# A change to a kernel

A Trainium2 kernel in raw Bass. Each change is traced through the code before it is run; then its result is given, and at the end why.

## The inputs

From the reference program:

~~~python
D_MODEL = 1024
BATCH = 1
SEQ = 256
DEPTH = 2
GRID_W = 64
CTX_LEN = 256
A_WIDTH = D_MODEL // 4
A_GROUPS = 4
A_GDIM = A_WIDTH // A_GROUPS
CHUNK = 128
B_HEAD_DIM = 64
B_HEADS = (D_MODEL // 2) // B_HEAD_DIM
B_KV_HEADS = B_HEADS // 4
B_WIDTH = B_HEADS * B_HEAD_DIM
WINDOW = 128
BLOCK = 128
C_V_DIM = 64
C_QK_DIM = C_V_DIM // 2
C_HEADS = (D_MODEL // 4) // C_V_DIM
C_WIDTH = C_HEADS * C_V_DIM
Q_BLOCK = 128
MIX_WIDTH = A_WIDTH + B_WIDTH + C_WIDTH
PROJ_SIZES = (2 * A_WIDTH, B_WIDTH, B_KV_HEADS * B_HEAD_DIM, B_KV_HEADS * B_HEAD_DIM,
              C_HEADS * 2 * C_QK_DIM, C_HEADS * 2 * C_QK_DIM, C_WIDTH)
PROJ_WIDTH = sum(PROJ_SIZES)
D_FF = 256 * ((8 * D_MODEL // 3 + 255) // 256)
CONV_W = 3
ROPE_BASE = 10000.0
EPS = 1e-6
N_MIXERS = 2
N_HEADS = 8
KV_HEADS = 2
GROUP = N_HEADS // KV_HEADS
HEAD_DIM = D_MODEL // N_HEADS
Q_DIM = N_HEADS * HEAD_DIM
KV_DIM = KV_HEADS * HEAD_DIM
AXIS_DIM = HEAD_DIM // 2
AXIS_PAIRS = AXIS_DIM // 2
D_FF_2 = 2816
def setup_inputs(seed=0):
    out = dict(first_inputs(seed))
    for name, value in second_inputs(seed + 1).items():
        if name != "x":
            out[name + "_2"] = value
    return out
def setup_inputs(seed=0):
    import zlib
    import numpy as np
    out = dict(_drawn_inputs(seed))
    spreads = {}
    factors = {'b_ada': 3.798,
     'norm1_g': 8.0,
     'norm2_g': 8.0,
     'a_bs': 8.0,
     'b_qnorm': 8.0,
     'b_knorm': 8.0,
     'b_sink': 8.0,
     'c_qnorm': 8.0,
     'c_knorm': 8.0,
     'c_lam': 8.0,
     'c_subln': 56.928,
     'conv_b': 8.0,
     'g_pre_mix_2': 3.428,
     'g_post_mix_2': 21.528,
     'g_post_ffn_2': 23.712,
     'g_q_2': 21.843,
     'g_k_2': 23.475,
     'b_pool_2': 64.0,
     'pool_scale_2': 29.264,
     'conv_b_2': 28.447,
     'b_mod_2': 3.312,
     'g_pre_ffn_2': 7.162}
    for name, (base, spread) in spreads.items():
        noise = np.random.default_rng([zlib.crc32(name.encode()), seed]).standard_normal(out[name].shape)
        drawn = base * np.exp(spread * noise) if base else spread * noise
        out[name] = __import__('jax').numpy.asarray(drawn.astype(out[name].dtype))
    for name, factor in factors.items():
        out[name] = (out[name] * factor).astype(out[name].dtype)
    return out
~~~

## The kernel

This version passes the check below. Parts that the changes do not touch are left out, as marked.

~~~python
import math
from contextlib import ExitStack
import numpy as np
import concourse.bass as bass
from concourse import mybir
F32, F32R, BF16 = mybir.dt.float32, mybir.dt.float32r, mybir.dt.bfloat16
ALU = mybir.AluOpType
ACT = mybir.ActivationFunctionType
AX = mybir.AxisListType
P = 128
D = 1024
KT = D // P
SEQ = 256
D_FF = 2816
FT = D_FF // P
EPS = 1e-6
NLAYER = 4
IS_L = [True, True, False, False]
TN = [512, 512, 512, 256]
TT = [512, 256, 256, 256]
LAM_INIT = [0.8 - 0.6 * math.exp(-0.3 * i) for i in range(2)]
NEG = -float(2 ** 100)
NPROJ = [16, 16, 12, 4]
NOUT = [8, 8, 8, 0]
NUP = 2 * FT
DOWN_KT = [6, 5, 6, 5]
NDOWN = 4 * KT
LAYER_BLOCKS = [NPROJ[l] + NOUT[l] + NUP + NDOWN for l in range(NLAYER)]
BASE = [sum(LAYER_BLOCKS[:l]) for l in range(NLAYER + 1)]
OUT0 = [BASE[l] + NPROJ[l] for l in range(NLAYER)]
UP0 = [OUT0[l] + NOUT[l] for l in range(NLAYER)]
DOWN0 = [UP0[l] + NUP for l in range(NLAYER)]
TPROJ = [17, 16, 12, 8]
# ... lines 34 to 43 left out
ROUNDS = [(0, "n1"), (0, "n2"), (1, "n1"), (1, "n2"), (2, "n1"), (2, "p1"), (2, "n2"), (2, "p2"),
          (3, "n1"), (3, "p1"), (3, "n2"), (3, "p2")]
ROUND = {k: i for i, k in enumerate(ROUNDS)}
# ... lines 47 to 68 left out
CCOL = {}
# ... lines 70 to 76 left out
NUNIT = [64, 32, 16, 0]
NITEM = [48, 24, 16, 0]
NGROUP = [8, 4, 4, 0]
# ... lines 80 to 87 left out
def stat_cols(l):
# ... lines 89 to 91 left out
    for n in names:
        kind, nh, nt, _ = qk_kind(l, n)
# ... lines 94 to 98 left out
def build(nc, A):
    ctx = ExitStack()
    with ctx:
# ... lines 102 to 115 left out
        HH = sb("HH", [P, KT, 512], F32R)
        HL = sb("HL", [P, KT, 512], F32R)
        RAW = [sb(f"RAW{s}", [P, 8, P]) for s in range(4)]
        WHI, WLO = sb("WHI", [P, 4, 8, P], F32R), sb("WLO", [P, 4, 8, P], F32R)
# ... lines 120 to 129 left out
        CST = sb("CST", [P, NCST])
# ... lines 131 to 139 left out
        w0 = top[0]
# ... lines 141 to 183 left out
        banks = [ctx.enter_context(nc.psum_tensor(f"B{i}", [P, 512], F32)) for i in range(8)]
        GB, MODP, STAT, RB = banks[4], banks[5], banks[6], banks[7]
        def sem(name):
            return ctx.enter_context(nc.semaphore(name))
# ... lines 188 to 190 left out
        hi_done, lo_done, blk_used, drained = sem("hi_done"), sem("lo_done"), sem("blk_used"), sem("drained")
# ... lines 192 to 202 left out
        nt_ready, nh_ready, nl_ready, resid = sem("nt_ready"), sem("nh_ready"), sem("nl_ready"), sem("resid")
        affine, tap0, silu_done, prod, mid_hi, mid_lo = (sem("affine"), sem("tap0"), sem("silu_done"), sem("prod"),
                                                         sem("mid_hi"), sem("mid_lo"))
# ... lines 206 to 210 left out
        sc_mm, nm_done, p_done, pd_done, pt_mm, pt_ev, pv_mm = (sem("sc_mm"), sem("nm_done"), sem("p_done"),
# ... lines 212 to 215 left out
        mt_mm, m_hi, m_lo, stored = sem("mt_mm"), sem("m_hi"), sem("m_lo"), sem("stored")
        a_lo, tile_mm, acc_sq, acc_done = sem("a_lo"), sem("tile_mm"), sem("acc_sq"), sem("acc_done")
# ... lines 218 to 223 left out
        ident = CST[:, CCOL["ident"]:CCOL["ident"] + P]
        epsc = cst("eps")
        def mod(l, part, kt, cond=0):
# ... lines 227 to 232 left out
        def loop(eng, n, body, peel=False):
            if peel:
                body(0, False)
            with eng.Fori(1 if peel else 0, n - 1, 1) as i:
                body(i, False)
            body(n - 1, True)
# ... lines 239 to 287 left out
        ITEMS = [items(l) for l in range(3)]
        SCALE = {"b": 64 ** -0.5, "c": 32 ** -0.5, "s": 128 ** -0.5}
        SBANK = [banks[0], banks[1], banks[4]]
        OBANK = [banks[6], banks[7]]
        mt_base = [0, 8, 12]
# ... lines 293 to 353 left out
        def _(sp):
# ... lines 355 to 360 left out
            def load(n4, s, src, kts):
                if not (isinstance(n4, int) and n4 == 0):
                    sp.wait_ge(lo_done, 4 * n4 - 3 + s)
                sp.dma_start(RAW[s][:, 0:kts, :].rearrange("p a b -> p (a b)"), src).then_inc(raw_ready[s], 16)
            for l in range(NLAYER):
# ... lines 366 to 386 left out
                with sp.Fori(0, KT, 1) as m:
                    for s in range(4):
                        k0 = sum(DOWN_KT[:s])
                        load(DOWN0[l] // 4 + m, s,
                             A["wdn"][bass.ds((KT * l + m) * P, P), k0 * P:(k0 + DOWN_KT[s]) * P], DOWN_KT[s])
# ... lines 392 to 396 left out
        def _(gp):
            gp.dma_start(LP[:].rearrange("p a b c -> p (a b c)"), A["lam"]).then_inc(lam_in, 16)
            def unit(g, kt):
                u, row = unit_index(g, kt), (8 * (g - 1) + kt) * P
                if unit_before(u) is not None:
                    gp.wait_ge(gw_used, unit_before(u) + 1)
                gp.dma_start(GW[HOME[u]][:].rearrange("p a b -> p (a b)"), A["wmod1"][row:row + P, :]
                             ).then_inc(gw_ready[HOME[u]], 16)
            def fetch(g, n, to, ready):
                row = (8 * (g - 1) + n // 2) * P
                gp.dma_start(to.rearrange("p a b -> p (a b)"),
                             A["wmod1"][row:row + P, 1024 * (n % 2):1024 * (n % 2) + 1024]).then_inc(ready, 16)
            def weigh(g):
# ... lines 410 to 414 left out
                for n in range(16):
                    win = WIN[g][n % 2][:]
                    gp.wait_ge(win_ready[n % 2], 16 * (8 * w + n // 2 + 1))
                    for v, r in enumerate(WEIGHED[g]):
# ... lines 419 to 421 left out
                        if n < 2:
                            gp.tensor_scalar(acc, win, c, None, ALU.mult).then_inc(weighed, 1)
                            continue
                        if k:
                            gp.wait_ge(weighed, k)
                        gp.tensor_scalar(WTMP[g], win, c, None, ALU.mult).then_inc(w_mul, 1)
                        gp.wait_ge(w_mul, k + 1 - 2 * nv - 4 * w)
                        gp.tensor_tensor(acc, acc, WTMP[g], ALU.add).then_inc(weighed, 1)
                    gp.wait_ge(weighed, done + nv * (n + 1))
                    if n + 2 < 16:
                        fetch(g, n + 2, win, win_ready[n % 2])
            def tables(l):
                if l:
                    gp.wait_ge(blk_used, BASE[l])
                if IS_L[l]:
                    gp.dma_start(TAB[:], A["tab_l"]).then_inc(tab_in[l], 16)
                    gp.dma_start(WST[:].rearrange("p a b -> p (a b)"), A["ws"][P * l:P * l + P, :]).then_inc(
                        tab_in[l], 16)
                    gp.dma_start(BS[:].rearrange("p a b -> p (a b)"), A["bs"][P * l:P * l + P, :]).then_inc(
                        tab_in[l], 16)
                elif l == 2:
                    gp.dma_start(TAB[:, 0:640], A["tab_s"]).then_inc(tab_in[l], 16)
                else:
                    gp.dma_start(CNT[:].rearrange("p a b -> p (a b)"), A["cnt"]).then_inc(tab_in[l], 16)
            def spread(l, q):
                col, _, _ = scols[l]
                _, nh, nt, _ = qk_kind(l, qk_names[l][q])
                c = 120 + col[qk_names[l][q]]
                k = total([9, 9, 10], l) + q
                gp.wait_ge(qrr, k + 1)
                if q >= 2:
                    gp.wait_ge(qrb, k - 1)
                gp.tensor_copy(RE[:, q % 2, 0:nt * P].rearrange("p (a b) -> p a b", b=P // nh),
                               SM[:, c:c + nt * nh].unsqueeze(2).broadcast_to((P, nt * nh, P // nh))
                               ).then_inc(qre, 1)
            def pads(l, q):
                gp.wait_ge(qrope, total([9, 9, 10], l) + q + 1)
                for j in range(2 if q == 0 else 4):
                    m = cst("half", j) if q == 0 else cst("strip", j)
                    k = j if q == 0 else 2 + 4 * (q - 1) + j
                    gp.tensor_scalar(KP[:, k, :], QK[:, q, :], m, None, ALU.mult).then_inc(keys_ready, 1)
            def proj(l):
                for i in range(NSLOT[l]):
# ... lines 465 to 468 left out
                    root, _, rot = lagged(l, i)
                    if root is not None:
                        spread(l, root)
                    if rot is not None and rot < 3 and IS_L[l]:
                        pads(l, rot)
            gp.wait_ge(cst_in, 32)
            gp.wait_ge(mw_ready[3], 16)
            tables(0)
            unit(1, 0)
# ... lines 478 to 485 stand in the diff
                if n >= 6:
                    gp.wait_ge(weighed_v, n - 5)
                fetch(4 + n // 16, n % 16, WINV[n % 6][:], winv_ready[n % 6])
            tables(1)
            proj(1)
            gp.wait_ge(blk_used, OUT0[1])
            gp.wait_ge(weighed_v, 32)
            weigh(6)
            gp.dma_start(X[:, :, 256:512], A["ctx2"].rearrange("p (k t) -> p k t", k=KT)).then_inc(ctx2_in, 16)
# ... lines 495 to 513 stand in the diff
            for kt in range(1, 8):
                unit(11, kt)
        @block.scalar
        def _(act):
            act_f = nc.scalar.activation
            def hi_split(n4, s, kts):
                act.wait_ge(raw_ready[s], 16 * n4 + 16)
                if not (isinstance(n4, int) and n4 == 0):
                    act.wait_ge(blk_used, 4 * n4 - 3 + s)
                act_f(WH[s][:, 0:kts, :], RAW[s][:, 0:kts, :], ACT.Copy).then_inc(hi_done, 1)
# ... lines 524 to 526 left out
            def row_out(g):
                if isinstance(g, int) and g == 0:
# ... lines 529 to 542 left out
            def late_squares(key, c):
                l, which = key
                r = ROUND[key]
                if which[0] == "p":
                    act.wait_ge(drained, TBASE[l] + 2 * c + 2)
                else:
                    act.wait_ge(resid, 8 * (POST[l - 1, "p2"] if which == "n1" else POST[l, "p1"]) + 2 * c + 2)
# ... lines 550 to 553 left out
            def roots(key):
                l, which = key
                r = ROUND[key]
                nt = (TN[l] if which == "n1" else TT[l]) // P
# ... lines 558 to 560 left out
                act_f(RS[:, 0:nt], STAT[:, 0:nt], ACT.Sqrt, scale=1.0 / D, bias=epsc).then_inc(rs_ready, 1)
            def norm_hi(key):
                l, which = key
                t = TN[l] if which == "n1" else TT[l]
                part = 0 if which == "n1" else 3
                base = norm_count[ROUND[key]]
                if key == (1, "n1"):
                    row_out(4)
                elif key == (2, "n1"):
                    act.wait_ge(gw_used, unit_index(7, 3) + 1)
                for kt in range(KT):
                    act.wait_ge(nt_ready, base + kt + 1)
                    for s in range(segs[t]):
                        if key == (3, "n1"):
                            act_f(PW[0][:, kt, 8:264], NORM[t][:, kt % 4, :], ACT.Identity, bias=mod(l, part, kt, 0))
                        out = HG[:, kt, :] if key == (3, "n1") else HH[:, kt, 256 * s:256 * s + 256]
# ... lines 577 to 579 left out
            def norm(key):
# ... lines 581 to 585 left out
                if key != (0, "n1"):
# ... lines 587 to 594 left out
            def tile_squares(l, which, m, a, bank):
                r, t = norm_after(l, which)
                if l == 1 and which == "down" and isinstance(m, int):
                    act.wait_ge(ctx2_in, 16)
                first = isinstance(m, int) and m == 0
# ... lines 600 to 602 left out
                if not IS_L[l]:
                    act_f(out, bank[:, 0:t], ACT.Square).then_inc(acc_sq, 1)
# ... lines 605 to 611 left out
            def proj(l):
                col, _, _ = scols[l]
                nq = total([9, 9, 10], l)
                part = PART0[l]
                for i in range(NSLOT[l]):
                    if i < TPROJ[l]:
                        T = TILES[l][i]
                        name, n, bank = T["name"], BASE[l] + T["b"], banks[i % 3]
                        t = proj_tokens(l, name)
                        if T["last"]:
                            act.wait_ge(blk_used, n + T["blocks"])
# ... lines 623 to 625 left out
                        if name in qk_names[l]:
# ... lines 627 to 629 left out
                            act_f(SQ[:, i % 2, 0:t], bank[:, 0:t], ACT.Square).then_inc(qsq, 1)
                            act_f(out, bank[:, 0:t], ACT.Copy).then_inc(drained, 1)
                        elif name[:2] == "au":
                            act_f(AU[:, int(name[2]), 0:t], bank[:, 0:t], ACT.Gelu_apprx_tanh).then_inc(drained, 1)
# ... lines 634 to 639 left out
                    root, _, _ = lagged(l, i)
                    if root is not None:
                        name = qk_names[l][root]
                        kind, nh, nt, _ = qk_kind(l, name)
# ... lines 644 to 658 left out
            def attention(l):
                its = ITEMS[l]
                ub, ib, gbs = total(NUNIT, l), total(NITEM, l), total(NGROUP, l)
                def exps(it):
                    for m in range(len(it["maps"])):
                        u = it["u"] + m
                        nk = it["keys"][1] - it["keys"][0]
                        act.wait_ge(nm_done, ub + u + 1)
                        if u >= 4:
                            first = next(j for j in its if j["u"] <= u - 4 < j["u"] + len(j["maps"]))
                            act.wait_ge(pt_mm, ib + first["n"] + 1)
                        act_f(PB[:, u % 4, 0:nk], SBANK[u % 3][:, 0:nk], ACT.Exp, bias=SM[:, 320 + u:321 + u],
                              scale=SCALE[it["kind"]], accum_out=SM[:, 384 + u:385 + u]).then_inc(p_done, 1)
# ... lines 672 to 675 left out
                def copy_pt(it):
# ... lines 677 to 681 left out
                    act_f(PTS[:, i % 2, 0:nk], banks[2 + i % 2][:, 0:nk], ACT.Copy).then_inc(pt_ev, 1)
# ... lines 683 to 690 left out
                def gated_hi(b):
                    act.wait_ge(amul, 2 * l + b + 1)
                    act_f(HH[:, b, 0:TT[l]], AU[:, b, 0:TT[l]], ACT.Copy).then_inc(a_hi, 1)
                def mix_hi(j):
                    qt, c, n, m = mix_groups(l)[j]
                    act.wait_ge(mt_mm, mt_base[l] + j + 1)
# ... lines 697 to 716 left out
            def w_out(l):
                for m in range(NOUT[l]):
                    n = OUT0[l] + m
                    bank = banks[m % 4]
                    if m == 6:
                        warm(ACT.Sqrt)
                    if not IS_L[l]:
                        act.wait_ge(blk_used, n + 1)
                        tile_squares(l, "out", m, m % 2, bank)
                        act_f(YB[:, m, :], bank[:, 0:256], ACT.Copy, scale=DER[:, 2, m, 0:1]).then_inc(drained, 1)
# ... lines 727 to 730 left out
            def w_up(l):
                t = TT[l]
                def body(i, last):
                    for j in range(2):
# ... lines 735 to 743 left out
                        act.wait_ge(blk_used, 4 * n4 + s0 + 1)
                        act_f(yg, banks[s0][:, 0:t], ACT.Identity, scale=g_w(1), bias=cbg).then_inc(affine, 1)
# ... lines 746 to 748 left out
                        act.wait_ge(blk_used, 4 * n4 + s0 + 2)
                        if IS_L[l]:
# ... lines 751 to 754 left out
                            act_f(yv, banks[s0 + 1][:, 0:t], ACT.Identity, scale=v_w, bias=cbv).then_inc(affine, 1)
# ... lines 756 to 761 left out
                        act_f(mid, yv if isinstance(i, int) else Y[:, 2 * j + 1:2 * j + 2, 0:t], ACT.Copy).then_inc(
# ... lines 763 to 767 left out
            def w_down(l):
                def body(i, last):
                    if last:
                        warm(ACT.Sqrt)
                    for a in range(2):
                        for s in range(4):
                            n4 = DOWN0[l] // 4 + 2 * i + a
                            act.wait_ge(blk_used, 4 * n4 + s + 1)
# ... lines 776 to 805 left out
            for l in range(NLAYER):
# ... lines 807 to 814 left out
                else:
                    act.wait_ge(gw_used, unit_index(10, 3) + 1)
                    for g in range(4):
                        act.wait_ge(pooled, g + 1)
                        act_f(HH[:, 2 * g:2 * g + 2, 0:256], HG[:, 2 * g:2 * g + 2, :], ACT.Copy).then_inc(pool_hi, 1)
# ... lines 820 to 831 left out
        def _(dve):
# ... lines 833 to 838 left out
            def lo_split(n4, s, kts):
                dve.wait_ge(hi_done, 4 * n4 + s + 1)
                v.tensor_tensor(WL[s][:, 0:kts, :], RAW[s][:, 0:kts, :], WH[s][:, 0:kts, :].bitcast(F32),
                                ALU.subtract).then_inc(lo_done, 1)
# ... lines 843 to 863 left out
            def roots(r, nt):
                dve.wait_ge(rs_ready, r + 1)
                v.reciprocal(RR[:, 0:nt], RS[:, 0:nt]).then_inc(rr_ready, 1)
                dve.wait_ge(rb_ready, r + 1)
            def norm(key):
# ... lines 869 to 906 left out
                def lo(kt):
# ... lines 908 to 917 left out
                    ins.then_inc(nl_ready, 1)
                for kt in range(KT):
                    if kt >= 4:
                        dve.wait_ge(nh_ready if key == (3, "n1") else nl_ready, base + kt - 3)
# ... lines 922 to 933 left out
            def proj(l):
                names = qk_names[l]
                nq = total([9, 9, 10], l)
                col, _, _ = scols[l]
# ... lines 938 to 947 left out
                for i in range(NSLOT[l]):
                    root, norm_q, rot = lagged(l, i)
                    if norm_q is not None:
                        _, _, nt, gain = qk_kind(l, names[norm_q])
# ... lines 952 to 959 left out
                    if root is not None:
                        _, nh, nt, _ = qk_kind(l, names[root])
                        c = col[names[root]]
                        dve.wait_ge(qrs, nq + root + 1)
                        v.reciprocal(SM[:, 120 + c:120 + c + nh * nt], SM[:, c:c + nh * nt]).then_inc(qrr, 1)
# ... lines 965 to 969 left out
            def attention(l):
                its = ITEMS[l]
                ub, ib, gbs = total(NUNIT, l), total(NITEM, l), total(NGROUP, l)
                def maxima(it):
                    for m in range(len(it["maps"])):
# ... lines 975 to 977 left out
                        dve.wait_ge(sc_mm, ub + u + 1)
# ... lines 979 to 986 left out
                    if it["kind"] == "b" and it["last"]:
                        g, u0 = it["qt"], it["u"] - 7
                        dve.wait_ge(nm_done, ub + it["u"] + 1)
                        v.tensor_tensor(SM[:, 8 * g:8 * g + 8], SM[:, 320 + u0:328 + u0], vec(l, "sink", 0, 8),
                                        ALU.add).then_inc(sink_in, 1)
                def combine(it):
                    u = it["u"]
                    nk = it["keys"][1] - it["keys"][0]
                    dve.wait_ge(p_done, ub + u + 2)
# ... lines 996 to 1002 left out
                def group(it):
                    g, qt, kind = it["grp"], it["qt"], it["kind"]
                    bank = OBANK[g % 2]
# ... lines 1006 to 1037 left out
                def v_squares():
                    nq = TT[l] // P
                    dve.wait_ge(drained, TBASE[l] + TPROJ[l])
# ... lines 1041 to 1066 left out
                def gated_lo(b):
                    dve.wait_ge(a_hi, 2 * l + b + 1)
                    v.tensor_tensor(HL[:, b, 0:TT[l]], AU[:, b, 0:TT[l]], HH[:, b, 0:TT[l]].bitcast(F32),
                                    ALU.subtract).then_inc(a_lo, 1)
                def mix_lo(j):
                    qt, c, n, m = mix_groups(l)[j]
                    dve.wait_ge(m_hi, mt_base[l] + j + 1)
# ... lines 1074 to 1081 left out
                    ins.then_inc(m_lo, 1)
# ... lines 1083 to 1119 left out
            def w_out(l):
                for m in range(NOUT[l]):
                    if IS_L[l]:
                        dve.wait_ge(blk_used, OUT0[l] + m + 1)
# ... lines 1124 to 1130 left out
            def w_up(l):
# ... lines 1132 to 1135 left out
                def body(i, last):
                    for j in range(2):
# ... lines 1138 to 1162 left out
                        else:
                            dve.wait_ge(silu_done, pg + 1)
                            dve.wait_ge(blk_used, 4 * n4 + s0 + 2)
                            v.tensor_tensor(yv, banks[s0 + 1][:, 0:t], yg, ALU.mult).then_inc(drained, 1)
# ... lines 1167 to 1187 left out
            def w_down(l):
                def body(i, last):
                    for a in range(2):
                        for s in range(4):
                            n4 = DOWN0[l] // 4 + 2 * i + a
                            if s == 3 and IS_L[l]:
                                dve.wait_ge(blk_used, 4 * n4 + s + 1)
# ... lines 1195 to 1204 left out
                            if s == 0 and not (isinstance(i, int) and i == 0):
                                accumulate(l, "down", 2 * i + a - 1, 1 - a)
                            if l < 3 and a == 1 and s == 0 and isinstance(i, int) and i == 0:
                                mod_apply((3, 6, 9)[l], int(l > 0))
                if l == 0:
                    for i in range(KT // 2):
                        body(i, i == KT // 2 - 1)
                else:
                    loop(dve, KT // 2, body, peel=True)
                accumulate(l, "down", 7, 1)
            def pool(l):
                nbase = norm_count[ROUND[3, "n1"]]
                def pool_lo(g):
                    dve.wait_ge(pool_hi, g + 1)
                    v.tensor_tensor(HL[:, 2 * g:2 * g + 2, 0:256], HG[:, 2 * g:2 * g + 2, :],
                                    HH[:, 2 * g:2 * g + 2, 0:256].bitcast(F32), ALU.subtract).then_inc(nl_ready, 2)
                v.memset(PW[0][:, :, 0:8], 0.0)
                link(v.memset(PW[0][:, :, 264:272], 0.0))
                dve.wait_ge(nh_ready, nbase + 8)
# ... lines 1224 to 1226 left out
                for g, (a, b, h) in enumerate(order):
                    k0 = 2 * g
                    if h == 0:
                        lo_, hi_ = 1, PADW
                        left, right = PW[a][:, k0:, 0:PADW - 1], PW[a][:, k0:, 1:PADW]
                    else:
                        lo_, hi_ = lo_ + h, hi_ - h
                        left, right = PW[a][:, k0:, lo_ - h:hi_ - h], PW[a][:, k0:, lo_ + h:hi_ + h]
                    link(v.tensor_tensor(PW[b][:, k0:, lo_:hi_], left, right, ALU.add))
                    s = PW[b][:, k0:k0 + 2, 8:264]
                    link(v.tensor_tensor(s, s, CNT[:, g, :].unsqueeze(1).broadcast_to((P, 2, 256)), ALU.mult))
                    v.tensor_tensor(HG[:, k0:k0 + 2, :], s, HG[:, k0:k0 + 2, :], ALU.subtract).then_inc(pooled, 1)
# ... lines 1239 to 1241 left out
                for o in range(KT):
                    dve.wait_ge(blk_used, BASE[3] + o // 2 + 1)
                    v.tensor_scalar(YB[:, o, :], banks[o % 4][:, 0:256], vec(3, "bpool", o), vec(3, "pscale", o),
# ... lines 1245 to 1270 left out
            for l in range(NLAYER):
                if l:
                    derive(l, 0)
                norm((l, "n1"))
# ... lines 1275 to 1281 left out
                else:
                    pool(l)
                if not IS_L[l]:
                    norm((l, "p1"))
                norm((l, "n2"))
                w_up(l)
                w_down(l)
                if not IS_L[l]:
                    norm((l, "p2"))
# ... lines 1291 to 1305 stand in the diff
                for j, q in enumerate(qs):
                    cols = slice(P * q, P * q + P)
                    out = bank[:, w * j:w * j + w].rearrange("p (a b) -> p a b", b=P)
                    for k in range(8):
                        wh, wl = WHI[:, s:s + blocks, k, :], WLO[:, s:s + blocks, k, :]
                        mm(out, HH[:, k, cols], wh, start=k == 0, stop=False)
                        mm(out, HH[:, k, cols], wl, start=False, stop=False)
                        ins = mm(out, HL[:, k, cols], wh, start=False, stop=k == 7)
                return ins
            def mod_kt(kt, W):
                for j in range(4):
                    ins = mm(GB[32 * j:32 * j + 32, :], CV[:, 4 * kt:4 * kt + 32], W[:, j, :], start=kt == 0,
# ... lines 1318 to 1325 left out
            def weighed_sum(g):
# ... lines 1327 to 1331 left out
                for v, r in enumerate(WEIGHED[g]):
                    for j in range(4):
                        ins = mm(GB[32 * j:32 * j + 32, :].rearrange("p (a b) -> p a b", b=256),
                                 cst("pick", 31 - r, 32), WACC[g][v][:, 2 * j:2 * j + 2, :], start=v == 0,
                                 stop=v == len(WEIGHED[g]) - 1)
                ins.then_inc(wsum_mm, 1)
            def fill(g, kts):
                for kt in kts:
                    mod_unit(g, kt)
            def mod_turn(g):
                pe.wait_ge(gb_ev, g + 1)
                if g:
                    pe.wait_ge(mod_add, g)
# ... lines 1345 to 1351 stand in the diff
                ins.then_inc(stat_mm, 1)
            def norm_sum(r, kt, a, t, first, at=0):
                late = 8 * sum(k not in EARLY for k in range(r))
                pe.wait_ge(sq_ready, late + kt + 1)
                for q in range(t // P):
                    ins = mm(STAT[:, q:q + 1], SQ[:, a, at + P * q:at + P * q + P], cst("ones"), start=first and q == 0,
                             stop=True, skip_group_check=True)
                ins.then_inc(stat_mm, 1)
            def norm_sums(key):
                l, which = key
                r = ROUND[key]
                nt = (TN[l] if which == "n1" else TT[l]) // P
                if r == 0:
                    acc_sum(r, 512)
                elif key in LATE:
                    for kt in range(KT):
                        if kt == 6 and key in TURNED:
                            mod_turn(TURNED[key])
# ... lines 1370 to 1375 stand in the diff
                ins.then_inc(rb_ready, 1)
                if key in FILL_SPREAD:
# ... lines 1378 to 1383 stand in the diff
                           (3, "p1"): (11, [4, 5, 6, 7])}
            def proj(l):
                names = qk_names[l]
                base = norm_count[ROUND[l, "n1"]]
                col, _, _ = scols[l]
                nq = total([9, 9, 10], l)
                store = QK if IS_L[l] else SQK
                def sums(q):
                    kind, nh, nt, _ = qk_kind(l, names[q])
# ... lines 1393 to 1396 left out
                    for t in range(nt):
                        c = col[names[q]] + nh * t
                        ins = mm(STAT[:, c:c + nh], SQ[:, q % 2, P * t:P * t + P], w, start=True, stop=True)
                    ins.then_inc(qstat, 1)
                def spread(q):
# ... lines 1402 to 1404 left out
                    for t in range(qk_kind(l, names[q])[2]):
                        ins = nc.tensor.transpose(RB[:, P * t:P * t + P], RE[:, q % 2, P * t:P * t + P], ident)
                    ins.then_inc(qrb, 1)
                def rotate(q):
# ... lines 1409 to 1413 left out
                    mm(banks[3][:, 0:256], TAB[:, c:c + P], store[:, q, 0:256], start=True,
                       stop=True).then_inc(qrot, 1)
                for i in range(NSLOT[l]):
                    if i < TPROJ[l]:
                        T = TILES[l][i]
                        n, bank = BASE[l] + T["b"], banks[i % 3]
                        pe.wait_ge(lo_done, n + T["blocks"])
                        if i >= 3:
                            pe.wait_ge(drained, TBASE[l] + i - 2)
                        if T["qs"] is None:
                            ins = products(n % 4, 8, bank, proj_tokens(l, T["name"]),
                                           ready=(nl_ready, base) if i == 0 else None)
                        else:
                            ins = products_tok(n % 4, T["blocks"], bank, T["qs"])
                        if T["last"]:
                            ins.then_inc(blk_used, T["blocks"])
# ... lines 1430 to 1432 left out
                    if root is not None:
                        sums(root)
                    if (l, i) in ((0, 9), (1, 3), (1, 8), (2, 10)):
                        mod_turn({(0, 9): 1, (1, 3): 4, (1, 8): 5, (2, 10): 7}[l, i])
                    if l == 0 and i < 16:
                        mod_unit(1 + i // 8, i % 8)
                    if l == 2 and i in (2, 4, 7):
                        mod_unit(7, {2: 5, 4: 6, 7: 7}[i])
                    if spr is not None:
                        spread(spr)
# ... lines 1443 to 1448 stand in the diff
            def attention(l):
                its = ITEMS[l]
                ub, ib, gbs = total(NUNIT, l), total(NITEM, l), total(NGROUP, l)
                store, keys = (QK, KP) if IS_L[l] else (SQK, SQK)
                nq = total([9, 9, 10], l)
                pe.wait_ge(drained, TBASE[l] + TPROJ[l])
                pe.wait_ge(qrope, nq + len(qk_names[l]))
                if IS_L[l]:
                    pe.wait_ge(keys_ready, 10 * l + 10)
                    pe.wait_ge(bfc, l + 1)
                def scores(it):
                    a, b = it["keys"]
# ... lines 1461 to 1466 stand in the diff
                        window = it["kind"] == "b" and qt < 2
                        ins = mm(bank[:, 0:b - a], store[:, q, P * qt:P * qt + P], keys[:, k, a:b], start=True,
                                 stop=not window)
                        if window:
                            c = P * (1 - qt)
                            ins = mm(bank[:, c:c + P], BFC[:, 0, :], BFC[:, 1 + qt, :], start=False, stop=True)
                        ins.then_inc(sc_mm, 1)
                def turn(it):
                    i = it["n"]
                    nk = (it["keys"][1] - it["keys"][0]) // P
                    if it["kind"] == "c":
                        pe.wait_ge(pd_done, total([16, 8], l) + sum(j["kind"] == "c" for j in its[:i]) + 1)
                    else:
                        pe.wait_ge(p_done, ub + it["u"] + 1)
                    if i >= 2:
                        pe.wait_ge(pt_ev, ib + i - 1)
                    for k in range(nk):
                        ins = nc.tensor.transpose(banks[2 + i % 2][:, P * k:P * k + P],
                                                  PB[:, it["u"] % 4, P * k:P * k + P], ident)
                    ins.then_inc(pt_mm, 1)
                def values(it):
# ... lines 1488 to 1490 left out
                    if it["first"] and it["grp"] >= 2:
                        pe.wait_ge(group_out, gbs + it["grp"] - 1)
                    c = it["col"] * it["dv"]
                    for k in range(nk):
                        ins = mm(OBANK[it["grp"] % 2][:, c:c + it["dv"]], PTS[:, i % 2, P * k:P * k + P],
                                 it["val"](it["keys"][0] // P + k), start=k == 0, stop=k == nk - 1)
                    ins.then_inc(pv_mm, 1)
                def gated_mix(b):
# ... lines 1499 to 1502 left out
                    for t in range(TT[l] // P):
                        for e in range(2):
                            g = 2 * b + e
                            ins = mm(banks[5][64 * e:64 * e + 64, P * t:P * t + P], AV[:, t, 64 * g:64 * g + 64],
                                     WST[:, g, :], start=True, stop=True)
                    ins.then_inc(amix, 1)
                def mix(j):
# ... lines 1510 to 1513 left out
                        pe.wait_ge(group_out, gbs + j + 1)
                    if IS_L[l]:
                        pe.wait_ge(amul, 2 * l + 2)
                    else:
                        pe.wait_ge(mod_add, 8)
                    if j:
                        pe.wait_ge(m_lo, mt_base[l] + j)
                    for k in range(n):
                        ins = nc.tensor.transpose(banks[5][:, P * k:P * k + P],
# ... lines 1523 to 1528 stand in the diff
                        turn(its[j - 2])
                    if 3 <= j < len(its) + 3:
# ... lines 1531 to 1549 stand in the diff
                    fill(3 if l == 0 else 8, [2, 3] if l == 0 else [0, 1])
                acc_sum(r, t)
            def w_up(l):
                t = TT[l]
                def body(i, last):
                    n4 = UP0[l] // 4 + i
                    for s in range(4):
                        pe.wait_ge(lo_done, 4 * n4 + s + 1)
                        pe.wait_ge(drained, TUP0[l] + 4 * i + s - 3)
                        products(s, 8, banks[s], t, ready=(nl_ready, nbase) if s == 0 else None).then_inc(blk_used, 1)
                nbase = norm_count[ROUND[l, "n2"]]
                loop(pe, FT // 2, body)
                if l in (1, 2):
                    weighed_sum(6 if l == 1 else 9)
            def w_down(l):
                t = TT[l]
                def body(i, last):
                    for a in range(2):
                        n4 = DOWN0[l] // 4 + 2 * i + a
                        pe.wait_ge(drained, TDOWN0[l] + 2 * i + a - 1)
                        for s in range(4):
                            pe.wait_ge(lo_done, 4 * n4 + s + 1)
                            k0 = sum(DOWN_KT[:s])
                            products(s, DOWN_KT[s], banks[a], t, k0=k0, H=MIDH[t], L=MIDL[t], first=s == 0,
                                     stop=s == 3, ready=(mid_lo, 2 + FT * l + k0) if isinstance(i, int) and i == 0
                                     and a == 0 else None).then_inc(blk_used, 1)
                            if l < 3 and isinstance(i, int) and i == 0 and a == 0 and s == 2:
                                mod_turn((3, 6, 9)[l])
                r, tn = norm_after(l, "down")
                loop(pe, KT // 2, body, peel=True)
# ... lines 1580 to 1584 left out
            norm_sums((0, "n1"))
# ... lines 1586 to 1592 left out
            for l in range(NLAYER):
                if l:
                    norm_sums((l, "n1"))
# ... lines 1596 to 1599 left out
                else:
                    base = norm_count[ROUND[3, "n1"]]
                    for b in range(4):
                        pe.wait_ge(lo_done, BASE[3] + b + 1)
                        pe.wait_ge(nl_ready, base + 2 * b + 2)
                        for e in range(2):
# ... lines 1606 to 1608 left out
                            ins = products(b, 2, banks[o % 4], 256, k0=2 * b, w0=2 * e)
                        ins.then_inc(blk_used, 1)
                if not IS_L[l]:
                    norm_sums((l, "p1"))
                norm_sums((l, "n2"))
                w_up(l)
                w_down(l)
                if not IS_L[l]:
                    norm_sums((l, "p2"))
def _constants():
    c = np.zeros((P, NCST), np.float32)
    c[:, CCOL["ident"]:CCOL["ident"] + P] = np.eye(P)
# ... lines 1621 to 1645 left out
def _blocks(w, kts=KT):
# ... lines 1647 to 1731 left out
~~~

## The check

Each version is built for the chip and then run in the instruction-level simulator with its race detector on. The run must end, and the outputs must be finite and agree with the reference within bounds. A version can fail by a data race, a semaphore race, a deadlock, NaN or inf, wrong values, a read of memory that it has not written, or a refusal by the build. The simulator fills memory that was never written with NaN and refuses most reads of bytes that still belong to an earlier tile.

## Change 1, to the kernel above

~~~diff
--- before.py
+++ after.py
@@ -478,8 +478,8 @@
             unit(1, 1)
             proj(0)
             unit(3, 0)
-            gp.wait_ge(blk_used, OUT0[0] + 1)
             for kt in range(1, 8):
+                gp.wait_ge(blk_used, OUT0[0] + kt)
                 unit(3, kt)
             gp.wait_ge(blk_used, DOWN0[0])
             for n in range(32):
@@ -495,19 +495,21 @@
             gp.wait_ge(blk_used, DOWN0[1])
             gp.wait_ge(wsum_mm, 3)
             for kt in range(7):
+                gp.wait_ge(blk_used, DOWN0[1] + 4 * kt)
                 unit(7, kt)
             tables(2)
             proj(2)
             for kt in range(3):
                 unit(8, kt)
-            gp.wait_ge(blk_used, OUT0[2] + 1)
             for kt in range(3, 8):
+                gp.wait_ge(blk_used, OUT0[2] + min(2 * kt - 5, 8))
                 unit(8, kt)
             gp.wait_ge(gw_used, unit_index(8, 7) + 1)
             weigh(9)
             gp.wait_ge(blk_used, DOWN0[2])
             gp.wait_ge(wsum_mm, 4)
             for kt in range(8):
+                gp.wait_ge(blk_used, DOWN0[2] + min(4 * kt, 24))
                 unit(10, kt)
             unit(11, 0)
             tables(3)
@@ -1291,15 +1293,18 @@
         @block.tensor
         def _(pe):
             mm = nc.tensor.matmul
-            def products(s, kts, bank, t, k0=0, H=HH, L=HL, first=True, stop=True, w0=0, ready=None):
-                for k in range(kts):
+            def products(s, kts, bank, t, k0=0, H=HH, L=HL, first=True, stop=True, w0=0, ready=None, ks=None):
+                ks = ks or list(range(kts))
+                for k in ks:
                     if ready:
+                        if k and H is HH:
+                            keep(2 if t == 256 else 4, RB[:, 256:512] if t == 256 else banks[3])
                         pe.wait_ge(ready[0], ready[1] + k + 1)
                     a, b = H[:, k0 + k, 0:t], L[:, k0 + k, 0:t]
                     wh, wl = WH[s][:, w0 + k, :], WL[s][:, w0 + k, :]
-                    mm(bank[:, 0:t], wh, a, start=first and k == 0, stop=False)
+                    mm(bank[:, 0:t], wh, a, start=first and k == ks[0], stop=False)
                     mm(bank[:, 0:t], wh, b, start=False, stop=False)
-                    ins = mm(bank[:, 0:t], wl, a, start=False, stop=stop and k == kts - 1)
+                    ins = mm(bank[:, 0:t], wl, a, start=False, stop=stop and k == ks[-1])
                 return ins
             def products_tok(s, blocks, bank, qs):
                 w = P * blocks
@@ -1345,7 +1350,11 @@
                 for q in range(4):
                     ins = nc.tensor.transpose(MODP[:, P * q:P * q + P], ROW[:, P * q:P * q + P], ident)
                 ins.then_inc(sel_done, 1)
+            def keep(n, out):
+                for _ in range(n):
+                    mm(out[:, 0:P], ident, ident, start=True, stop=True)
             def acc_sum(r, t):
+                keep(KEEP_SUM[r], RB[:, 256:512])
                 pe.wait_ge(acc_done, 7 * EARLY[r] + 7)
                 for q in range(t // P):
                     ins = mm(STAT[:, q:q + 1], ACC[:, P * q:P * q + P], cst("ones"), start=True, stop=True)
@@ -1370,6 +1379,7 @@
                         norm_sum(r, kt, kt // 2 % 2, 256, kt == 0, 256 * (kt % 2))
                 if key in FILL_ROOT:
                     fill(*FILL_ROOT[key])
+                keep(KEEP_ROOT.get(key, 0), RB[:, 256:512])
                 pe.wait_ge(rr_ready, r + 1)
                 for q in range(nt):
                     ins = nc.tensor.transpose(RB[:, P * q:P * q + P], RR[:, q:q + 1].broadcast_to((P, P)), ident)
@@ -1378,6 +1388,11 @@
                     fill(*FILL_SPREAD[key])
                 if key == (1, "n1"):
                     weighed_sum(5)
+                keep(KEEP_NORM.get(key, 0), RB[:, 256:512] if nt == 2 else banks[3])
+            KEEP_SUM = {ROUND[k]: 0 for k in ROUNDS}
+            KEEP_SUM.update({ROUND[1, "n2"]: 8, ROUND[1, "n1"]: 5, ROUND[3, "p2"]: 6})
+            KEEP_ROOT = {(1, "n1"): 2, (1, "n2"): 3, (2, "n2"): 2, (3, "n1"): 2, (3, "p1"): 2, (3, "n2"): 2, (3, "p2"): 3}
+            KEEP_NORM = {(1, "n1"): 5, (1, "n2"): 7, (2, "n1"): 5, (2, "n2"): 6, (3, "n1"): 24, (3, "n2"): 6}
             FILL_ROOT = {(0, "n2"): (3, [4]), (2, "n1"): (7, [2]), (2, "p1"): (8, [2]), (2, "p2"): (10, [2])}
             FILL_SPREAD = {(0, "n2"): (3, [5, 6, 7]), (2, "n1"): (7, [3, 4]), (2, "p1"): (8, [3, 4, 5, 6, 7]),
                            (2, "p2"): (10, [3, 4, 5, 6, 7]), (3, "n1"): (11, [0, 1, 2, 3]),
@@ -1443,6 +1458,8 @@
                     if rot is not None:
                         if rot == 0:
                             pe.wait_ge(tab_in[l], 48 if IS_L[l] else 16)
+                        if i >= TPROJ[l]:
+                            keep(4, banks[4])
                         rotate(rot)
                 if l == 0:
                     mod_turn(2)
@@ -1461,6 +1478,8 @@
                     qt = it["qt"]
                     for m, (q, k) in enumerate(it["maps"]):
                         u = it["u"] + m
+                        if u == 3:
+                            keep(7, banks[5])
                         if u >= 3:
                             pe.wait_ge(p_done, ub + u - 2)
                         bank = SBANK[u % 3]
@@ -1523,6 +1542,9 @@
                                                   (OT if IS_L[l] else SOT)[:, qt, c + P * k:c + P * k + P], ident)
                     ins.then_inc(mt_mm, 1)
                 for j in range(len(its) + 8):
+                    if j == len(its) + 3:
+                        pe.wait_ge(p_done, ub + NUNIT[l])
+                        out_early(l, 0)
                     if j < len(its):
                         scores(its[j])
                     if 2 <= j < len(its) + 2:
@@ -1531,19 +1553,27 @@
                         values(its[j - 3])
                     for kind, k in STEPS[l].get(j, []):
                         gated_mix(k) if kind == "a" else mix(k)
+            def out_early(l, m):
+                pe.wait_ge(m_lo, mt_base[l] + (TT[l] // P if IS_L[l] else 3))
+                if IS_L[l]:
+                    pe.wait_ge(a_lo, 2 * l + 2)
+                n = OUT0[l] + m
+                pe.wait_ge(lo_done, n + 1)
+                products(n % 4, 8, banks[m], TT[l], stop=False, ks=OUT_KS[l][:4])
+            OUT_KS = [[0, 1, 6, 7, 2, 3, 4, 5], [0, 1, 6, 7, 2, 3, 4, 5], list(range(8))]
             def w_out(l):
                 if not NOUT[l]:
                     return
                 r, t = norm_after(l, "out")
+                out_early(l, 1)
                 pe.wait_ge(m_lo, mt_base[l] + len(mix_groups(l)))
-                if IS_L[l]:
-                    pe.wait_ge(a_lo, 2 * l + 2)
                 for m in range(8):
                     n = OUT0[l] + m
                     pe.wait_ge(lo_done, n + 1)
                     if m >= 4:
                         pe.wait_ge(drained, TOUT0[l] + m - 3)
-                    products(n % 4, 8, banks[m % 4], TT[l]).then_inc(blk_used, 1)
+                    products(n % 4, 8, banks[m % 4], TT[l], first=m >= 2,
+                             ks=OUT_KS[l][4:] if m < 2 else None).then_inc(blk_used, 1)
                     if l == 0 and m in (2, 5):
                         fill(3, [m // 3])
                 if l != 1:
~~~

### Trace

1. Hunks in order.
- GpSimd: `unit(3/7/8/10, kt)` gain `blk_used` waits.
- `products`: gains `ks`, and `keep` between k steps, into `RB[:, 256:512]` (banks[7]) or `banks[3]`.
- `keep(n, out)`: n matmuls of `ident` into `out[:, 0:P]`, start=True, no wait and no increment. `acc_sum` calls it on banks[7].
- `norm_sums`: `keep` before `rr_ready` (banks[7]) and at the end (banks[7] or banks[3]), plus the KEEP tables.
- `proj`: `keep(4, banks[4])` (GB) before `rotate` when `i >= TPROJ[l]`.
- `scores`: `keep(7, banks[5])` (MODP) at u == 3.
- `attention`/`w_out`: `out_early` starts blocks 0 and 1 in banks[0] and banks[1], and `OUT_KS` splits the k order.

2. GpSimd waits: can one need a block that PE reaches only after the unit? `unit(3, kt)` waits for OUT0[0]+kt. PE does `fill(3, [0])` after block m=2 and `fill(3, [1])` after m=5 (count 6, wait 1). Units 2 and 3 need counts 2 and 3 and are filled after all 8. Kts 4 to 7 need at most 7 and belong to the n2 round. For `unit(8, kt)` the waits are 1, 3, 5, 7 and min(9, 8)=8 for kt 3 to 7, used in the p1 round after w_out. `unit(7, 6)` waits for DOWN0[1]+24 and `unit(10, 7)` for DOWN0[2]+24, both below the 32 blocks of w_down. Units 7 from kt 2 are filled from (2,"n1"), and 10 from (2,"p2"). No cycle appears.

3. `out_early(l, 0)` at j == len(its)+3. Banks[0] is SBANK[0], and the wait `p_done, ub + NUNIT[l]` covers every Exp read. DVE maxima precede `nm_done`, on which Exp waits. It runs before `scores` would, and none remain. The group opens with start on ks[0] and closes later with first=False for m < 2, stop on ks[-1]; between them no other start touches banks[0] or [1]. For L, ks[:4] = 0,1,6,7: the first two and last two mixer chunks. `m_lo` waits for TT/P groups, and `a_lo` moved into out_early. Whether those groups are chunks 6 and 7 rests on `mix_groups`, left out. `lo_done, OUT0+1` inside attention needs the splits to precede the remaining mixes on ACT and DVE; those lines are left out too.

4. `products` in `w_up`, layer 0. TT[0] = 512, so the target is `banks[3]`. `ready=(nl_ready, nbase) if s == 0` is given on every trip, H is HH, and k = 1..7 each emit four matmuls. Trip i=0: banks[3] has not been written by this phase.
Trip i=1, s=0: PE has just issued s=3 of trip 0 into banks[3]. It then waits `drained, TUP0[0] + 4*1 + 0 - 3` = TUP0+1, so only the s=0 tile is promised drained. `nl_ready` was met long before. At k=1 `keep(4, banks[3])` writes banks[3][:, 0:128] with start=True.
Who reads that tile? With j=1, s0=2, after `blk_used >= 4*n4 + 4`, ACT does `act_f(yv, banks[s0 + 1][:, 0:t], ...)`. That can only begin when s=3 completes, exactly when PE proceeds.

5. Could another wait order that read before the keep? The candidate is `lo_done, 4*n4 + 1` for the next group. Its split needs `hi_done`, whose copy waits `blk_used >= 4*n4' - 3`: only the previous s=0 block. So by its own waits the split may precede the bank 3 read. Its position in the ACT and DVE bodies is left out, and a position after the tile 3 read would order them. The `drained` lag of three tiles promises nothing about tile 3. Middle trip i=5: wait TUP0+17, tile 3 of trip 4 is number 20, same gap. The last trip, i=10, is alike. The printed waits leave banks[3] unprotected.

6. The other branch, t=256: `RB[:, 256:512]`. Layer 1 n2 has nt = 2. After the transposes and `rb_ready`, `keep(7, RB[:, 256:512])` runs at once. DVE waits for `rb_ready` and then normalises through RB[:, 0:256] (the reading lines are in the left-out part of norm, but that is what rb_ready releases). The columns differ, but the bank and quadrants are the same. The Trainium skill's PSUM page says a TensorE write and a VectorE read in one bank and quadrant at once raise a collision even at disjoint columns. Within `products`, keeps between k steps also run while DVE is on later kt. Nothing orders these.

7. `keep(7, banks[5])` at u == 3. In layer 0, proj ends with `mod_turn(2)`, whose transposes write MODP = banks[5] and raise `sel_done`. DVE then reads MODP and raises `mod_add`. Attention opens with waits on `drained`, `qrope`, `keys_ready` and `bfc`; none names `mod_add`. The keep precedes the `p_done` wait of u=3. It writes MODP[:, 0:128] perhaps before DVE has read it: a race whose result would be wrong modulation. Where DVE's read comes is unprinted, so this stays possible.

8. `keep(4, banks[4])` in layer 0. GB holds group 2 from `mod_unit(2, 7)` at i=15. TPROJ[0] = 17, so rotations from i=17 on, if layer 0 has any, would write GB[:, 0:128], while the wait on `gb_ev, 3` stands in `mod_turn(2)`, after the loop. ACT's row copy of GB may lie between; its place is left out. Layer 2 turns group 7 at i=10, before i=12, and layer 1 turns group 5 at i=8, so those close through `gb_ev`.

9. Operand legality: `ident` is an F32 slice, both operands matching, 128 columns into an F32 bank. `keep` and the KEEP tables are closures bound before the first call at `norm_sums((0, "n1"))`. The build should accept them.

10. Weighing. No deadlock or refusal stands out. Four unordered accesses were found: banks[3] in layer 0's w_up, banks[7] beside the norm's reads, MODP at u=3 and GB at the late rotations. In program order the GB and MODP cases come earliest, though they hang on unprinted order. The banks[3] overwrite recurs on each trip from 1, and its `drained` wait is plainly two tiles or more short. The forecast is a data race reported by the detector, ahead of any wrong value.

Verdict before the run: it fails with a data race (chance of passing: 9 in 100).

### Result

The version failed with a data race.

~~~text
PsumBankConflict: PSUM bank conflict (core 0): Activation READ(B3) and the earlier PE WRITE(B3) both use PSUM bank 3, partitions 0-31, and nothing orders them: the earlier instruction is PE instruction #1465 and engine Activation is only synchronized with PE instructions through #1452.
Prior Instruction I-9143 :  PE Matmult out=[dt.float32@B3_set:[[512, 128], [1, 128]]] in=[dt.float32@CST_66_set:[[209, 128], [1, 128]], dt.float32@CST_66_set:[[209, 128], [1, 128]]] start_tensor_calc=True stop_tensor_calc=True tile_size=(128, 128) tile_position=(0, 0) 
Current Instruction I-2263 : ACT Activation out=[dt.float32@Y_59_set+1536:[[2048, 128], [1, 512]]] in=[dt.float32@B3_set:[[512, 128], [1, 512]], dt.float32@VEC_65_set:R[Activation_tmp_2255][[686, 128], [1, 1]], dt.float32@VEC_65_set:R[Activation_tmp_2261][[686, 128], [1, 1]], 0] func=ActivationFunctionType.Identity  update:S[affine]++1
~~~

## Trying a fix

Step 4 found this: the prior Matmult is the `keep` of `products` on B3; the current Activation reads `banks[3]`, and Activation is synchronized only through PE #1452, not #1465. Gaps matter only on trip 0. Step 6's RB targets share the slip and move to `banks[3]`.

~~~diff
--- before.py
+++ after.py
@@ -1299,5 +1299,5 @@
                     if ready:
                         if k and H is HH:
-                            keep(2 if t == 256 else 4, RB[:, 256:512] if t == 256 else banks[3])
+                            keep(2 if t == 256 else 4, banks[3])
                         pe.wait_ge(ready[0], ready[1] + k + 1)
                     a, b = H[:, k0 + k, 0:t], L[:, k0 + k, 0:t]
@@ -1389,5 +1389,5 @@
                 if key == (1, "n1"):
                     weighed_sum(5)
-                keep(KEEP_NORM.get(key, 0), RB[:, 256:512] if nt == 2 else banks[3])
+                keep(KEEP_NORM.get(key, 0), banks[3])
             KEEP_SUM = {ROUND[k]: 0 for k in ROUNDS}
             KEEP_SUM.update({ROUND[1, "n2"]: 8, ROUND[1, "n1"]: 5, ROUND[3, "p2"]: 6})
@@ -1587,7 +1587,8 @@
                         pe.wait_ge(lo_done, 4 * n4 + s + 1)
                         pe.wait_ge(drained, TUP0[l] + 4 * i + s - 3)
-                        products(s, 8, banks[s], t, ready=(nl_ready, nbase) if s == 0 else None).then_inc(blk_used, 1)
+                        products(s, 8, banks[s], t, ready=(nl_ready, nbase) if s == 0 and isinstance(i, int)
+                                 and i == 0 else None).then_inc(blk_used, 1)
                 nbase = norm_count[ROUND[l, "n2"]]
-                loop(pe, FT // 2, body)
+                loop(pe, FT // 2, body, peel=True)
                 if l in (1, 2):
                     weighed_sum(6 if l == 1 else 9)
~~~

With trip 0 peeled, all eight `nl_ready` waits and the `keep` matmuls happen once, before w_up first writes `banks[3]`; later trips need neither. The norm keeps follow `rr_ready`, by which the earlier readers of `banks[3]` have likely finished, and no longer share RB's bank with the norm. Layer 0 ran past the MODP keep unreported, and no report names the GB keep, so those stay. The risk is a hidden conflict in layers 1 to 3 or in `out_early`, since many ordering lines are left out. Chance of passing: 72 in 100.

The patched version gave wrong values.

~~~text
output 0 (1, 256, 1024): relative error 9.326e-01 (under 2e-2 is asked for); farthest at (0, 81, 608): 139.8128204345703 for -8.614022254943848
~~~

### A second try, on top of the first

The reported B3 conflict is gone and no other was reported; wrong values now show instead. The likely cause is step 7's `keep(7, banks[5])`. It writes an identity over MODP[:, 0:128] with no `mod_add` wait. A VectorE read placed after a `sc_mm` wait for unit 3 or later would be ordered behind that write, so it is no race, yet gets wrong modulation. `mix` waits for `mod_add, 8` only before its own write to `banks[5]`, which suggests such a late read. Step 8's `keep(4, banks[4])` may have the same slip, if layer 0 has rotations from i=17 on: group 2 may then still await its row copy, as `gb_ev, 3` is waited for in `mod_turn(2)`, after the loop. A repair needs targets holding nothing live: `banks[3]` before `turn(1)`, since `qrope` covers the rotations, and `banks[i % 3]` at the tile pipeline's own `drained` lag.

~~~diff
--- before.py
+++ after.py
@@ -1460,5 +1460,6 @@
                             pe.wait_ge(tab_in[l], 48 if IS_L[l] else 16)
                         if i >= TPROJ[l]:
-                            keep(4, banks[4])
+                            pe.wait_ge(drained, TBASE[l] + min(i - 2, TPROJ[l]))
+                            keep(4, banks[i % 3])
                         rotate(rot)
                 if l == 0:
@@ -1480,5 +1481,5 @@
                         u = it["u"] + m
                         if u == 3:
-                            keep(7, banks[5])
+                            keep(7, banks[3])
                         if u >= 3:
                             pe.wait_ge(p_done, ub + u - 2)
~~~

Unit 3 comes at j of at most 3, before `turn(1)` first writes `banks[3]`, so neither modulation nor probabilities are overwritten. The proj keeps now hit a bank whose last tile is drained, and GB keeps its group. The added wait has the tiles' usual lag, so a deadlock looks unlikely. The remaining risk is that the wrong values come from `out_early`, whose chunk order against `mix_groups` is left out. Chance of passing: 70 in 100.

The patched version passed the check.

The patched version passed; it was not run on a chip. It cures: the fillers stay, and the run shows no value lost in the banks that they now write. That `qrope` covers the last reads of `banks[3]` rests on left-out lines. W_up's later trips lose their fillers, and each late rotation gains a `drained` wait. By the printed waits the new bank needs it: at i = 12 in layer 2 the keep writes banks[0] and needs count `TBASE[2] + 10`, and PE had waited for `TBASE[2] + 9`. The last patch's two hunks ran together. Try 2 guessed at left-out lines for both late reads. Its "only before its own write" holds for layer 2; in layers 0 and 1 `mix` waits for `amul`.

## Why change 1 failed

Two rules decide it. The first is the checker's, and the PSUM page has it too: two engines in one bank and quadrant must be ordered. Before the change the next write to banks[3] was block s = 3, whose `drained` wait, TUP0+4i, covers the previous trip's tile. The keep came in block s = 0, three counts earlier.

The second is about live data: order removes a race, yet a write placed before the last read of a value still destroys it. Before the change, `mod_turn` and `mix` wrote MODP's bank behind waits for `mod_add` or `amul`; `gated_mix` writes it too, and the lines ahead of its matmuls are left out. The keep at u == 3 had no such wait. That this was the second fault is likely, since the read is left out and banks[4] moved in the same patch.

A chip is harmed too: the page reports an error and wrong reads for such collisions, and an overwritten value is wrong on any machine. Not run.

The trace in hindsight. The forecast was right about the reported fault. Steps 4 and 5 decided it: tile 4 against a promise of 1, and 20 against 17, three short each time. Step 3 gives the `m_lo` count and the chunks of the L layers alone; layer 2 waits for 3 groups and takes chunks 0 to 3.

Step 7 named the likely second fault, wrong modulation, but looked for it as a race; no run reported one there. Try 1 left that keep because layer 0 had run past it unreported, which says nothing about values. Step 6's keeps in `products` and at the end of `norm_sums` now use banks[3], and no run shows the old place as a conflict. Step 8's keep moved as well; no run shows it to be a fault. Step 10's "Four unordered accesses were found" is too strong: steps 7 and 8 had left theirs open, and layer 0 ran past step 7's keep with no report. Steps 3, 5, 6, 7 and 8 leaned on left-out lines.

To carry over. When filler matmuls are added inside a loop that rotates over PSUM banks, find on which trips their condition holds, and compare the `drained` count PE has waited for with the number of the tile last written to the filler's bank. If the count is short, some other wait must order that tile's read before the filler. Then ask whether any value in the columns that the filler writes is still to be read: a later read of them that is ordered behind the filler raises no race and returns the filler's data.
